# A change to a kernel

A Trainium2 kernel in Tile for eight cores. Each change is traced through the code before it is run; then its result is given, and at the end why.

## The inputs

From the reference program:

~~~python
D_MODEL = 1024
BATCH = 1
SEQ = 512
DEPTH = 2
CHUNK = 64
Q_BLOCK = 128
NORM_EPS = 1e-6
ROPE_THETA = 500000.0
A_HEADS = 8
A_KV_HEADS = 2
A_HEAD_DIM = 64
IDX_HEADS = 4
IDX_DIM = 64
TOPK_MAX = 256
ROT_DIM = A_HEAD_DIM // 4
B_HEADS = 8
B_HEAD_DIM = 64
B_LEFT_CHUNKS = 8
B_MAX_REL = 128
C_HEADS = 4
C_HEAD_DIM = 128
C_CONV = 4
A_WIDTH = A_HEADS * A_HEAD_DIM
A_KV_WIDTH = A_KV_HEADS * A_HEAD_DIM
B_WIDTH = B_HEADS * B_HEAD_DIM
C_WIDTH = C_HEADS * C_HEAD_DIM
BRANCH_WIDTH = 512
N_BRANCH = 3
IN_SPLITS = (A_WIDTH, A_KV_WIDTH, A_KV_WIDTH, IDX_HEADS * IDX_DIM, IDX_DIM, IDX_HEADS, A_WIDTH,
             B_WIDTH, B_WIDTH, B_WIDTH, B_WIDTH,
             C_WIDTH, C_WIDTH, C_WIDTH, C_HEADS, C_HEADS, C_WIDTH, C_WIDTH,
             N_BRANCH * D_MODEL)
IN_WIDTH = sum(IN_SPLITS)
kernel_name = 'hybrid_dsa_chunkattn_mlstm_block'
_drawn_inputs = setup_float32
def setup_float32(seed: int = 0) -> dict:
    key = jax.random.key(0)
    ks = jax.random.split(key, 13)
    f32 = jnp.float32
    x = jax.random.normal(ks[0], (BATCH, SEQ, D_MODEL), f32)
    norm_g = 1.0 + 0.01 * jax.random.normal(ks[1], (DEPTH, D_MODEL), f32)
    w_in = jax.random.normal(ks[2], (DEPTH, D_MODEL, IN_WIDTH), f32) * D_MODEL ** -0.5
    b_in = 0.01 * jax.random.normal(ks[3], (DEPTH, IN_WIDTH), f32)
    f_bias = jax.random.uniform(ks[4], (DEPTH, C_HEADS), f32, 3.0, 6.0)
    conv_w = jax.random.normal(ks[5], (DEPTH, C_CONV, 2 * C_WIDTH), f32) * C_CONV ** -0.5
    conv_b = 0.01 * jax.random.normal(ks[6], (DEPTH, 2 * C_WIDTH), f32)
    rel_bias = 0.1 * jax.random.normal(ks[7], (DEPTH, B_HEADS, 2 * B_MAX_REL + 1), f32)
    c_norm_w = 1.0 + 0.01 * jax.random.normal(ks[8], (DEPTH, C_WIDTH), f32)
    w_branch = jax.random.normal(ks[9], (DEPTH, N_BRANCH, BRANCH_WIDTH, D_MODEL), f32) * BRANCH_WIDTH ** -0.5
    w_out = jax.random.normal(ks[10], (DEPTH, D_MODEL, D_MODEL), f32) * D_MODEL ** -0.5
    final_g = 1.0 + 0.01 * jax.random.normal(ks[11], (D_MODEL,), f32)
    return {'x': x, 'norm_g': norm_g, 'w_in': w_in, 'b_in': b_in, 'f_bias': f_bias, 'conv_w': conv_w,
            'conv_b': conv_b, 'rel_bias': rel_bias, 'c_norm_w': c_norm_w, 'w_branch': w_branch,
            'w_out': w_out, 'final_g': final_g}
def setup_float32(seed=0):
    import zlib
    import numpy as np
    out = dict(_drawn_inputs(seed))
    spreads = {}
    factors = {'norm_g': 4.762, 'conv_b': 8.0, 'rel_bias': 8.0, 'c_norm_w': 8.0, 'final_g': 5.656}
    for name, (base, spread) in spreads.items():
        noise = np.random.default_rng([zlib.crc32(name.encode()), seed]).standard_normal(out[name].shape)
        drawn = base * np.exp(spread * noise) if base else spread * noise
        out[name] = __import__('jax').numpy.asarray(drawn.astype(out[name].dtype))
    for name, factor in factors.items():
        out[name] = (out[name] * factor).astype(out[name].dtype)
    return out
def setup_inputs():
    return {k: jnp.asarray(v).astype(jnp.bfloat16) for k, v in setup_float32(0).items()}
~~~

## The kernel

This version passes the check below. Parts that the changes do not touch are left out, as marked.

~~~python
import numpy as np
from concourse import mybir
import concourse.bass as bass
from concourse.kernels.custom_comms.mesh import tile_mesh_allgather_device, tile_mesh_alltoall_device
G8 = [list(range(8))]
ALL = ("core_a", "core_b", "hbm")
BF = mybir.dt.bfloat16
F16 = mybir.dt.float16
F32 = mybir.dt.float32
ALU = mybir.AluOpType
ACT = mybir.ActivationFunctionType
# ... lines 12 to 17 stand in the diff
        "rel_bias": (None, ALL, None),
        "f_bias": (None, ("core_a", "core_b")),
        "c_norm_w": (None, ("core_a", "core_b")),
    }
def _consts():
    half = 8
    inv = 1.0 / (500000.0 ** (np.arange(half, dtype=np.float32) * np.float32(2.0) / np.float32(16)))
    ang = np.arange(512, dtype=np.float32)[:, None] * inv[None, :].astype(np.float32)
    cos, sin = np.cos(ang).T.astype(np.float32), np.sin(ang).T.astype(np.float32)
    ch = np.ones((64, 512), np.float32)
    sh = np.zeros((64, 512), np.float32)
    ch[0:8] = cos; ch[8:16] = cos
    sh[0:8] = sin; sh[8:16] = sin
    cosq = np.concatenate([ch, np.ones((64, 512), np.float32)], 0)
    sinq = np.concatenate([sh, np.zeros((64, 512), np.float32)], 0)
    rot = np.zeros((128, 128), np.float32)
# ... lines 34 to 37 left out
    ident = np.eye(128, dtype=np.float32)
    antid = ident[::-1].copy()
    k = np.arange(128)
    upper = (k[:, None] <= k[None, :]).astype(np.float32)
    ones = np.ones((128, 128), np.float32)
    pair = ((k[:, None] % 64) == (k[None, :] % 64)).astype(np.float32)
    packed = np.concatenate([cosq, sinq, pair, ident, antid, upper, ones, rot], 1)
    ci = np.stack([np.concatenate([ch, ch], 0)[:, 64 * c:64 * c + 64] for c in range(8)])
    si = np.stack([np.concatenate([sh, sh], 0)[:, 64 * c:64 * c + 64] for c in range(8)])
    own = np.concatenate([ci, si], 2)
    bm = np.zeros((2, 128, 4, 256), np.float32)
    for hf in range(2):
        for j in range(4):
            s = 128 * j + k[:, None]
            l = 256 * hf + np.arange(256)[None, :]
            bm[hf, :, j, :] = np.where(s <= l, 0.0, 1e9)
# ... lines 54 to 59 stand in the diff
def kernel(tc, ins, outs):
    nc = tc.nc
    out = outs[0]
    packed, own, bmv, admv = _consts()
    c_packed = nc.inline_tensor(packed, name="cpacked")
# ... lines 65 to 71 left out
    V, S, P, T = nc.vector, nc.scalar, nc.gpsimd, nc.tensor
    with tc.sbuf_pool(name="cst", bufs=1) as cp, tc.sbuf_pool(name="wt", bufs=2) as wp, \
            tc.sbuf_pool(name="wb", bufs=1) as wbp, tc.sbuf_pool(name="wk", bufs=1) as sp, \
            tc.sbuf_pool(name="wk2", bufs=2) as sp2, tc.psum_pool(name="ps", bufs=8) as pp:
        def bank(dtype=F32, shape=(128, 512)):
            return pp.tile(list(shape), dtype, name="ps", tag="ps")
        BRW = 1948
# ... lines 79 to 82 left out
        GN0 = wp.tile([128, 512], BF, name="GN")
        def load_gn(t, src, eng):
            for e in range(2):
                eng.dma_start(out=t[64 * e:64 * e + 64, :], in_=src[512 * e:512 * e + 512].partition_broadcast(64))
        load_gn(GN0, ins["norm_g"][0], nc.gpsimd)
        PK = cp.tile([128, 512], F32, name="PK")
        PKE = cp.tile([128, 256], F32, name="PKE")
        nc.sync.dma_start(out=PKE[:], in_=c_packed[:, 1024:1280])
        PAIR, ID32 = [PKE[:, 128 * i:128 + 128 * i] for i in range(2)]
        ANT, UPP, ONE32, ROT = [PK[:, 128 * i:128 + 128 * i] for i in range(4)]
        ONEB = cp.tile([128, 128], BF, name="ONEB")
        V.memset(ONEB[:], 1.0)
        ZB = cp.tile([128, 128], BF, name="ZB")
        V.memset(ZB[:], 0.0)
        MH = cp.tile([128, 1], F32, name="MH")
        V.memset(MH[:], -0.5)
        wj = cp.tile([128, 1], F32, name="wj")
        S.activation(out=wj[:], in_=MH[:], func=ACT.Exp)
        ZER = cp.tile([128, 1], F32, name="ZER")
        V.memset(ZER[:], 0.0)
        BR = cp.tile([128, BRW], BF, name="BR")
# ... lines 104 to 113 stand in the diff
        COSI, SINI = OWN[:, 0:64], OWN[:, 64:128]
        BT = cp.tile([128, 512], BF, name="BT")
        P.memset(BT[64:128, 448:512], NEG)
        ID16 = cp.tile([128, 128], F16, name="ID16")
        VT = cp.tile([128, 4, 260], F16, name="VT")
        P.memset(VT[:, :, 256:257], 1.0)
        CX = [cp.tile([128, 515], F16, name=f"cx{g}") for g in range(2)]
        for g in range(2):
            P.memset(CX[g][:, 0:3], 0.0)
        ANTB = cp.tile([128, 128], BF, name="ANTB")
        def late_consts():
            D = nc.sync.dma_start
            D(out=ADM[:], in_=c_adm[bass.ds(pid, 1), :, :].rearrange("o p f -> (o p) f"))
            D(out=BM[:], in_=c_bm[bass.ds(half, 1), :, :].rearrange("o p f -> (o p) f"))
# ... lines 128 to 134 stand in the diff
            w = ins["w_in"][l]
            b = ins["b_in"][l]
            D = nc.sync.dma_start
            if l:
                W["GN"] = wp.tile([128, 512], BF, name="GN")
                load_gn(W["GN"], ins["norm_g"][l], nc.sync)
            else:
                W["GN"] = GN0
            WI = wp.tile([128, 8, 388], BF, name="WI", bufs=1)
            for h in range(2):
                D(out=WI[:, 4 * h:4 * h + 4, 0:320], in_=w[512 * h:512 * h + 512, 768:1088].rearrange("(k p) c -> p k c", p=128))
            D(out=WI[:, :, 320:388], in_=w[:, 1024:1092].rearrange("(k p) c -> p k c", p=128))
            if l == 0:
                D(out=PK[:], in_=c_packed[:, 1280:1792])
                D(out=OWN[:], in_=c_own[bass.ds(pid, 1), :, :].rearrange("o p f -> (o p) f"))
                D(out=CS[:], in_=c_packed[0:16, 0:1024])
            R0 = BR[0:1, :]
            D(out=R0[:, 1176:1496], in_=b[768:1088].unsqueeze(0))
            D(out=R0[:, 1496:1564], in_=b[1024:1092].unsqueeze(0))
            WQ = wp.tile([128, 8, 384], BF, name="WQ", bufs=1)
            WV = wp.tile([128, 8, 258], BF, name="WV", bufs=1)
            WC = wp.tile([128, 8, 512], BF, name="WC", bufs=1)
            WG = wp.tile([128, 8, 384], BF, name="WG", bufs=1)
            FB = wp.tile([128, 1], BF, name="FB")
            CV = wp.tile([128, 12], BF, name="CV")
            RB = wp.tile([1, 257], BF, name="RB")
            CN = wp.tile([128, 128], BF, name="CN")
            W.update(WI=WI, WQ=WQ, WV=WV, WC=WC, WG=WG, FB=FB, CV=CV, RB=RB, CN=CN)
            def sl(dst, lo, hi, g, off, n, which=None):
                src = w[:, lo:hi].rearrange("(k p) (g c) -> p k g c", p=128, g=g)
                for i in (range(g) if which is None else which):
                    D(out=dst(i), in_=src[:, :, i, bass.ds(off, n)])
# ... lines 167 to 172 stand in the diff
            sl(lambda i: WQ[:, :, 128 * i + 64:128 * i + 128], 1604, 2628, 2, pid * 64, 64, [0])
            rw(64, (4, 264), b[1604:3652], 4, pid * 64, 64)
            sl(lambda i: WQ[:, :, 128:192], 512, 768, 2, kvh * 64, 64, [0])
            rw(128, (3, 264), b[3652:5188], 3, hc * 128, 128)
            sl(lambda i: WQ[:, :, 128 * i + 64:128 * i + 128], 1604, 2628, 2, pid * 64, 64, [1])
            rw(784, (2, 1), b[5188:5196], 2, hc, 1)
            D(out=FB[:], in_=ins["f_bias"][l].partition_broadcast(128))
# ... lines 180 to 185 stand in the diff
                sl(lambda i: WV[:, :, 256 + i:257 + i], 5188, 5196, 2, hc, 1)
            def rest2():
                rw(920, (2, 128), b[5196:6220], 2, hc * 128, 128)
                D(out=CV[:, 8:10], in_=ins["conv_b"][l].rearrange("(g c) -> c g", g=2)[bass.ds(hc * 128, 128), :])
                for g in range(2):
                    D(out=CV[:, 4 * g:4 * g + 4], in_=ins["conv_w"][l].rearrange("k (g c) -> c g k", g=2)[bass.ds(hc * 128, 128), g, :])
                sl(lambda i: WC[:, :, 128 * i:128 * i + 128], 3652, 5188, 3, hc * 128, 128, [0, 1])
                for dh in range(2):
                    D(out=R0[:, 1564 + 192 * dh:1564 + 192 * dh + 192].rearrange("o (n c) -> o n c", n=3),
# ... lines 195 to 200 stand in the diff
                gsrc = w[:, 6220:9292].rearrange("(k p) (n d c) -> p k n d c", p=128, n=3, d=2)
                for dh in range(2):
                    for n in range(3):
                        D(out=WG[:, :, 192 * dh + 64 * n:192 * dh + 64 * n + 64],
                          in_=gsrc[:, :, n, dh, bass.ds(pid * 64, 64)])
            return rest1
        def load_tail(l, W):
            D = nc.sync.dma_start
            WAB = wbp.tile([128, 8, 1024], BF, name="WAB")
            WCB = wbp.tile([128, 4, 1024], BF, name="WCB")
            WO = wbp.tile([128, 8, 1024], BF, name="WO")
            W.update(WAB=WAB, WCB=WCB, WO=WO)
            def part(i):
# ... lines 214 to 224 left out
            return part
        WARM = ONEB[:, 0:1].to_broadcast([128, 512])
        def warm(n):
            psw = bank()
            for _ in range(n):
                T.matmul(psw[:], ONEB[:], WARM, start=True, stop=True)
        def rstd_of(x, nw=0):
# ... lines 232 to 234 left out
            ss = sp2.tile([128, 1], F32, name="ss")
            S.activation(out=junk[:], in_=x, func=ACT.Square, accum_out=ss[:])
            ps = bank()
            T.matmul(ps[:, 0:1], PAIR, ss[:], start=True, stop=True)
            ms = sp2.tile([128, 1], F32, name="ms")
            V.tensor_scalar(out=ms[:], in0=ps[:, 0:1], scalar1=1.0 / 1024, scalar2=EPS, op0=ALU.mult, op1=ALU.add)
            rs = sp2.tile([128, 1], F32, name="rs")
# ... lines 242 to 259 stand in the diff
            pat = "R p h f -> S p R h f" if hl_n == 2 else "R p f -> S p R f"
            with tc.collective(replica_groups=G8, shared_outs=dst, sems=4, stream="h") as cc:
                inc = [cc.remote_dma_broadcast_einops(dst[b], src[b], remote_sem=cc.sems[b], repeat=pat) for b in range(4)]
                for b in range(4):
                    cc.wait_inc(cc.sems[b], inc[b], acquire=[dst[b]])
            return hown, hT
        cur = []
        def stage(n):
            if cur:
                cur.pop().__exit__(None, None, None)
            if n:
                c = nc.named_scope(n)
                c.__enter__()
                cur.append(c)
        def layer(l, W, Wn, x_cur, rest, tail):
            NHL = 2 if l == 0 else 1
            stage("norm")
            hown, hT = norm_T(x_cur[:], W["GN"], NHL)
            KT = [(b, e, hl) for b in range(4) for e in range(2) for hl in range(NHL)]
            KO = [(b, e, hl) for hl in range(2) for b in range(4) for e in range(2)]
            def rhs_all(b, e, hl):
                return hT[b][:, :, hl, 64 * e:64 * e + 64]
            def lhs_chunk(R, b, e, hl, n=1):
                return hT[b][:, R:R + n, hl, 64 * e:64 * e + 64] if n > 1 else hT[b][:, R, hl, 64 * e:64 * e + 64]
            stage("idx")
            BV = sp2.tile([128, 16], F32, name="BV")
# ... lines 286 to 308 stand in the diff
                for i, (b, e, hl) in enumerate(KO):
                    T.matmul(ps[:, o:o + 64], W["WI"][:, 4 * e + b, 128 * g:128 * g + 128],
                             hown[:, b, hl, 64 * e:64 * e + 64], start=i == 0, stop=False)
                T.matmul(ps[:, o:o + 64], BR[:, 1176 + 128 * g:1304 + 128 * g], ONEB[:, 0:64], start=False, stop=True)
            def irope(a, b):
                n = b - a
                psr = bank()
                T.matmul(psr[:, 0:64 * n], ROT, xi[:, a:b].rearrange("p g t -> p (g t)"), start=True, stop=True)
                V.tensor_tensor(out=xr[:, a:b], in0=xi[:, a:b], in1=COSI.unsqueeze(1).to_broadcast([128, n, 64]), op=ALU.mult)
                V.tensor_tensor(out=xs[:, a:b], in0=psr[:, 0:64 * n].rearrange("p (g t) -> p g t", g=n),
                                in1=SINI.unsqueeze(1).to_broadcast([128, n, 64]), op=ALU.mult)
                V.tensor_tensor(out=xr[:, a:b], in0=xr[:, a:b], in1=xs[:, a:b], op=ALU.add)
            iproj(2, psk, 0)
            S.copy(out=xi[:, 2], in_=psk[:, 0:64])
            iproj(0, psi, 0)
            irope(2, 3)
            tile_mesh_allgather_device(tc, ikT[:], xr[:, 2, :], "R p f -> S p R f", replica_groups=G8, stream="k")
# ... lines 326 to 342 stand in the diff
            stage("colb")
            psb = bank()
            cols = [0, 264, 792, 128, 392]
            for i, c in enumerate(cols):
                T.matmul(psb[:, i:i + 1], BR[:, c:c + 128], ONEB[:, 0:1], start=True, stop=True)
            BC = sp2.tile([128, 16], F32, name="BC")
            BCH = sp2.tile([128, 16], F32, name="BCH")
            V.tensor_copy(out=BC[:, 0:5], in_=psb[:, 0:5])
            V.tensor_scalar(out=BCH[:, 0:5], in0=psb[:, 0:5], scalar1=0.5, scalar2=None, op0=ALU.mult)
            V.tensor_scalar(out=BC[:, 0:1], in0=BC[:, 0:1], scalar1=0.125, scalar2=None, op0=ALU.mult)
            def proj(Wt, c0, n=128):
                ps = bank()
                for i, (b, e, hl) in enumerate(KT):
                    T.matmul(ps[0:n, :], Wt[:, 4 * e + b, c0:c0 + n], rhs_all(b, e, hl), start=i == 0, stop=i == len(KT) - 1)
                return ps
            x32s, qk = [], [None, None]
            def qk_evac(g, ps):
                x32 = sp.tile([128, 512], F32, name="x32", tag=("TA", "MB")[g])
                S.activation(out=x32[:], in_=ps[:], func=ACT.Identity, bias=BC[:, g:g + 1], scale=0.125 if g == 0 else 1.0)
                x32s.append(x32)
            def qk_rope(g):
# ... lines 364 to 371 left out
                P.tensor_tensor(out=x32[0:16, :], in0=t1[:], in1=t2[:], op=ALU.add)
            def qk_fin(g):
                stage("qkp")
                x32 = x32s[g]
                hi = sp.tile([128, 512], F16, name=f"hi{g}")
                S.copy(out=hi[:], in_=x32[:])
                qk[g] = (hi,)
                if NHL == 2:
                    lo = sp.tile([128, 512], F16, name=f"lo{g}")
                    P.tensor_tensor(out=lo[:], in0=x32[:], in1=hi[:], op=ALU.subtract)
                    qk[g] = (hi, lo)
            IF = sp.tile([128, 4, 2], F32, name="IF")
            def vproj(j):
                stage("vproj")
                ps = bank()
                for i, (b, e, hl) in enumerate(KT):
                    for a in range(2):
                        T.matmul(ps[64 * a:64 * a + 64, 0:258], lhs_chunk(2 * j + a, b, e, hl), W["WV"][:, 4 * e + b, :], start=i == 0, stop=False)
                for a in range(2):
# ... lines 391 to 420 stand in the diff
            def tk(n):
                for _ in range(n):
                    next(tkg, None)
            def need(k1, k2):
                tk(k1 if l == 0 else k2)
            def strip():
                ER = wp.tile([1, 640], BF, name="ER", bufs=1)
                RB = W["RB"]
                S.copy(out=ER[:, 0:384], in_=RB[:, 256:257].to_broadcast([1, 384]))
                rb_rev = bass.AP(RB[:].tensor, RB[:, 255:256].offset, [list(RB[:].ap[0]), [-1, 255]])
                S.copy(out=ER[:, 384:639], in_=rb_rev)
                scr = nc.dram_tensor(f"bscr{l}", [1, 640], BF)
                nc.sync.dma_start(out=scr[:, 0:639], in_=ER[:, 0:639])
                nc.sync.dma_start(out=BT[0:64, :], in_=bass.AP(scr, 0, [[1, 64], [1, 512]]))
                nc.sync.dma_start(out=BT[64:128, 0:448], in_=bass.AP(scr, 64, [[1, 64], [1, 448]]))
            stage("qkp")
            qk_evac(0, proj(W["WQ"], 0))
            stage("qkp")
            def kproj():
                stage("qkp")
                qk_evac(1, proj(W["WQ"], 128))
            if l == 0:
                kproj()
            for h in (1, 0, 3, 2):
# ... lines 445 to 452 stand in the diff
            vproj(1)
            stage("qkp")
            qk_rope(1)
            vproj(2)
            vproj(3)
# ... lines 458 to 460 left out
            def c_evac(g, ps):
                x16 = CX[g]
                S.activation(out=x16[:, 3:515], in_=ps[:], func=ACT.Identity, bias=BC[:, 3 + g:4 + g])
                if g == 0:
                    xo = sp.tile([128, 259], F16, name="cxo")
                    P.tensor_copy(out=xo[:], in_=x16[:, bass.ds(half * 256, 259)])
                    x16 = xo
                x16s.append(x16)
            cqk = []
            def c_conv(g):
# ... lines 471 to 473 left out
                for kk in range(4):
                    T.matmul(ps2[:, 0:N], dgs[4 * g + kk][:], x16[:, kk:kk + N], start=kk == 0, stop=kk == 3)
                th = sp2.tile([128, 512], F32, name="th")
                S.activation(out=th[:, 0:N], in_=ps2[:, 0:N], func=ACT.Tanh, scale=0.5, bias=BVH[:, g:g + 1])
                y5 = sp2.tile([128, 512], F32, name="y5")
                S.activation(out=y5[:, 0:N], in_=ps2[:, 0:N], func=ACT.Identity, bias=BVH[:, 2 + g:3 + g],
                             scale=0.5 * (128 ** -0.5 if g == 0 else 1.0))
                r16 = sp.tile([128, 512], F16, name=f"cr{g}")
                P.tensor_tensor(out=th[:, 0:N], in0=th[:, 0:N], in1=y5[:, 0:N], op=ALU.mult)
                P.tensor_tensor(out=r16[:, 0:N], in0=th[:, 0:N], in1=y5[:, 0:N], op=ALU.add)
                cqk.append(r16)
            stage("cproj")
            ps = proj(W["WC"], 0)
            stage("cstat")
            fg = sp.tile([128, 4], F32, name="fg")
            V.tensor_scalar(out=fg[:], in0=IF[:, :, 1], scalar1=FBC[:, 0:1], scalar2=None, op0=ALU.add)
            fa = sp.tile([128, 4], F32, name="fa")
            V.scalar_tensor_tensor(out=fa[:], in0=fg[:], scalar=-1.0, in1=fg[:], op0=ALU.mult, op1=ALU.min)
            c_evac(0, ps)
            S.activation(out=fa[:], in_=fa[:], func=ACT.Exp)
# ... lines 494 to 499 stand in the diff
            ps = proj(W["WC"], 128)
            c_evac(1, ps)
            stage("cstat")
            lf = sp.tile([128, 4], F32, name="lf")
            V.scalar_tensor_tensor(out=lf[:], in0=fg[:], scalar=0.0, in1=fa[:], op0=ALU.min, op1=ALU.subtract)
            lx = sp.tile([128, 4], F32, name="lx")
            V.memset(lx[:, 0:1], 0.0)
            V.tensor_tensor_scan(out=lx[:, 1:4], data0=ZER[:].to_broadcast([128, 3]), data1=lf[:, 0:3], initial=0.0, op0=ALU.add, op1=ALU.add)
# ... lines 508 to 510 left out
            psF = bank()
            T.matmul(psF[:, 0:4], UPP, lf[:], start=True, stop=False)
            T.matmul(psF[:, 0:4], ONE32, lx[:], start=False, stop=True)
# ... lines 514 to 516 left out
            V.tensor_tensor(out=GC[:], in0=IF[:, :, 0], in1=FC[:], op=ALU.subtract)
# ... lines 518 to 522 left out
            def oz(i2):
# ... lines 524 to 530 left out
                th = sp2.tile([128, 256], F32, name="tho")
# ... lines 532 to 550 left out
            P.tensor_copy(out=FO[:], in_=FC[:, bass.ds(half * 2, 2)])
            EW = sp.tile([128, 4, 256], F32, name="EW")
            for j in range(4):
                P.tensor_scalar(out=EW[:, j, :], in0=MO[:], scalar1=GC[:, j:j + 1], scalar2=None, op0=ALU.subtract)
            for jj in range(2):
                P.tensor_tensor(out=EW[:, 2 * jj:2 * jj + 2, :], in0=EW[:, 2 * jj:2 * jj + 2, :],
                                in1=BM[:, 512 * jj:512 * jj + 512].rearrange("p (a f) -> p a f", a=2), op=ALU.add)
            oz(1)
            stage("zg")
            psz = proj(W["WQ"], 256)
            SZ = sp.tile([128, 512], F32, name="SZ")
            thz = sp2.tile([128, 512], F32, name="th")
            S.activation(out=thz[:], in_=psz[:], func=ACT.Tanh, scale=0.5, bias=BCH[:, 2:3])
            z5 = sp2.tile([128, 512], F32, name="y5")
            S.activation(out=z5[:], in_=psz[:], func=ACT.Identity, scale=0.5, bias=BCH[:, 2:3])
            P.tensor_tensor(out=thz[:], in0=thz[:], in1=z5[:], op=ALU.mult)
            P.tensor_tensor(out=SZ[:], in0=thz[:], in1=z5[:], op=ALU.add)
            strip()
# ... lines 569 to 575 stand in the diff
                jk = sp2.tile([128, 128], F32, name="jk", tag="hh", bufs=1)
                V.scalar_tensor_tensor(out=jk[:], in0=MO[:, 128 * i:128 * i + 128], scalar=1.0, in1=ID32,
                                       op0=ALU.mult, op1=ALU.mult, accum_out=FL[:, i:i + 1])
            V.tensor_tensor(out=FL[:], in0=FL[:], in1=FO[:], op=ALU.add)
            V.tensor_scalar(out=FL[:], in0=FL[:], scalar1=-1.0, scalar2=80.0, op0=ALU.mult, op1=ALU.min)
            S.activation(out=FL[:], in_=FL[:], func=ACT.Exp)
            GDT = F32 if l == 0 else F16
            GS = sp.tile([128, 8, 192], GDT, name="GS")
            GR = sp.tile([128, 8, 192], GDT, name="GR")
            def gates():
                for s2 in range(4):
                    ps = bank()
                    for ss_ in range(2):
                        stage("gates")
                        R = 2 * s2 + ss_
                        for i, (b, e, hl) in enumerate(KT):
                            for dh in range(2):
                                T.matmul(ps[64 * dh:64 * dh + 64, 192 * ss_:192 * ss_ + 192], lhs_chunk(R, b, e, hl), W["WG"][:, 4 * e + b, 192 * dh:192 * dh + 192], start=i == 0, stop=False)
                        for dh in range(2):
                            T.matmul(ps[64 * dh:64 * dh + 64, 192 * ss_:192 * ss_ + 192], ONEB[:, 0:64], BR[:, 1564 + 192 * dh:1756 + 192 * dh], start=False, stop=True)
                        if ss_ == 1:
                            S.activation(out=GS[:, 2 * s2:2 * s2 + 2, :].rearrange("p s f -> p (s f)"), in_=ps[:, 0:384], func=ACT.Tanh, scale=0.5)
                            if s2 == 3:
                                tile_mesh_alltoall_device(tc, GR[:], GS[:], replica_groups=G8, stream="g")
                        yield
            gg = gates()
            def gt(n=1):
# ... lines 603 to 608 stand in the diff
                ps = bank()
                for a in range(2):
                    j = 2 * jj + a
                    T.matmul(ps[:, 256 * a:256 * a + 256], cqk[1][:, 128 * j:128 * j + 128], cqk[0][:, 0:256], start=True, stop=True)
                V.tensor_tensor(out=PC[:, 2 * jj:2 * jj + 2, :], in0=ps[:].rearrange("p (a f) -> p a f", a=2),
                                in1=EW[:, 2 * jj:2 * jj + 2, :], op=ALU.mult)
            ABs = [sp.tile([128, 8, 64], F16, name="AB")] * 2
            ABR = [sp.tile([128, 8, 64], F16, name="ABR")] * 2
            combos = [(0, 0), (0, 1), (1, 0)] if NHL == 2 else [(0, 0)]
            qhl, khl = qk
            psO = []
            prs = {}
            def S_pe(br, i):
                stage("att")
                o = 64 * br
                Wd = 128 * (i + 1)
# ... lines 625 to 636 stand in the diff
                Wd = 128 * (i + 1)
                ps = prs[br, i]
                nm = sp2.tile([128, 1], F32, name="nm", bufs=4)
                V.tensor_reduce(out=nm[:], in_=ps[:, 0:Wd], axis=AX.X, op=ALU.max, negate=True)
                pr = sp2.tile([128, 512], F16, name="pr", bufs=3)
                sm = sp2.tile([128, 1], F32, name="sm", bufs=4)
                S.activation(out=pr[:, 0:Wd], in_=ps[:, 0:Wd], func=ACT.Exp, bias=nm[:], accum_out=sm[:])
                prs[br, i] = (pr, sm)
            def Nx(br, i):
                stage("att")
                Wd = 128 * (i + 1)
                pr, sm = prs[br, i]
                V.reciprocal(out=sm[:], in_=sm[:])
                V.tensor_scalar(out=pr[:, 0:Wd], in0=pr[:, 0:Wd], scalar1=sm[:], scalar2=None, op0=ALU.mult)
            def Tx(br, i):
                stage("att")
                Wd = 128 * (i + 1)
                pr, sm = prs[br, i]
# ... lines 655 to 668 left out
            YC = sp.tile([128, 4, 64], F16, name="YC")
            YCR = sp.tile([128, 8, 64], F16, name="YCR")
            def ctail():
# ... lines 672 to 684 left out
                for i2 in range(2):
                    V.scalar_tensor_tensor(out=hh[:, i2], in0=psNv[:, i2, 0:128], scalar=dn[:, i2:i2 + 1], in1=OG[:, i2, :], op0=ALU.mult, op1=ALU.mult)
# ... lines 687 to 690 left out
                rr = sp2.tile([128, 2], F32, name="rr")
                V.tensor_scalar(out=rr[:], in0=mv[:, :, 1], scalar1=EPS, scalar2=None, op0=ALU.add)
                P.tensor_tensor(out=rr[:], in0=rr[:], in1=MH[:].to_broadcast([128, 2]), op=ALU.pow)
                yield
                stage("catt")
                for i2 in range(2):
                    V.tensor_scalar(out=hh[:, i2], in0=hh[:, i2], scalar1=mv[:, i2, 0:1], scalar2=rr[:, i2:i2 + 1], op0=ALU.subtract, op1=ALU.mult)
                P.tensor_tensor(out=hh[:], in0=hh[:], in1=ZG[:], op=ALU.mult)
                yield
                yield
                stage("catt")
                psT = bank()
                for i2 in range(2):
# ... lines 704 to 711 stand in the diff
            S_pe(*tiles[0])
            S_ev(*tiles[0])
            next(ct, None)
            S_pe(*tiles[1])
            S_ev(*tiles[1])
# ... lines 717 to 725 left out
                    PV(*tiles[k - 1])
                if k < 4:
                    next(ct, None)
                gt(1)
            PV(*tiles[7])
# ... lines 731 to 741 stand in the diff
            tmp = {}
            def br_mul(n, psn):
                stage("post")
                t = sp.tile([128, 512], F32, name=f"mt{n}", tag=("TA", "TC", "TD")[n])
                V.scalar_tensor_tensor(out=t[:].rearrange("p (r j) -> p r j", r=8), in0=gv[:, n], scalar=1.0,
                                       in1=psn[:].rearrange("p (r j) -> p r j", r=8), op0=ALU.add, op1=ALU.mult)
                tmp[n] = t
            stage("post")
            psC, psB, psA = bank(), bank(), bank()
            for h in range(4):
                for dh in range(2):
                    T.matmul(psC[64 * dh:64 * dh + 64, :], YC[:, h, :], W["WCB"][:, h, 512 * dh:512 * dh + 512], start=h == 0, stop=h == 3)
            br_mul(2, psC)
            psM = bank()
            T.matmul(psM[:], ZB[:], WARM, start=True, stop=False, skip_group_check=True)
# ... lines 757 to 781 left out
            for q in range(2):
                S.mul(out=mT[:, 2 * q:2 * q + 2, 0, :], in_=psMv[:, 2 * q:2 * q + 2], mul=0.5)
                if NHL == 2:
                    V.scalar_tensor_tensor(out=mT[:, 2 * q:2 * q + 2, 1, :], in0=psMv[:, 2 * q:2 * q + 2], scalar=0.5, in1=mT[:, 2 * q:2 * q + 2, 0, :], op0=ALU.mult, op1=ALU.subtract)
            psX = bank()
            for hl in range(NHL):
                for b in range(4):
                    for dh in range(2):
                        for eh in range(2):
                            T.matmul(psX[64 * eh:64 * eh + 64, :], mT[:, b, hl, 64 * dh:64 * dh + 64],
                                     W["WO"][:, 4 * dh + b, 512 * eh:512 * eh + 512],
                                     start=hl == 0 and b == 0 and dh == 0, stop=hl == NHL - 1 and b == 3 and dh == 1)
            xn = cp.tile([128, 512], F32, name=f"x{l + 1}", tag="xc", bufs=2)
            V.tensor_tensor(out=xn[:], in0=psX[:], in1=x_cur[:], op=ALU.add)
            return xn
        def body(Ws, x_cur):
            rest = load_a(0, Ws[0])
            late_consts()
# ... lines 800 to 806 stand in the diff
            rs = rstd_of(x2[:])
            ob = sp.tile([128, 512], BF, name="ob", tag="xbob")
            V.scalar_tensor_tensor(out=ob[:], in0=x2[:], scalar=rs[:], in1=GF[:], op0=ALU.mult, op1=ALU.mult)
            EV = sp.tile([128, 2, 8, 256], BF, name="EV", tag="hH")
# ... lines 811 to 819 left out
        x_cur = cp.tile([128, 512], F32, name="x0", tag="xc", bufs=2)
        S.copy(out=x_cur[:], in_=xb[:])
        with tc.manual_schedule(engines={SP, mybir.EngineType.PE, mybir.EngineType.DVE, mybir.EngineType.Activation}):
            body([{}, {}], x_cur)
~~~

## The check

Each version is built for the chip and then run in the instruction-level simulator with its race detector on. The run must end, and the outputs must be finite and agree with the reference within bounds. A version can fail by a data race, a semaphore race, a deadlock, NaN or inf, wrong values, a read of memory that it has not written, or a refusal by the build. The simulator fills memory that was never written with NaN and refuses most reads of bytes that still belong to an earlier tile. Tile gives a tile its slot at its first write; tiles of one tag take their slots in the order in which the code first writes them, while other ready work may be reordered; a deadlock over slots is found when the kernel is built.

## Change 1, to the kernel above

~~~diff
--- before.py
+++ after.py
@@ -12,6 +12,7 @@
 AX = mybir.AxisListType
 EPS = 1e-6
 NEG = -1e30
+BIG = float(2.0 ** 100)
 def input_shard_spec():
     return {
         "x": (None, ALL, None),
@@ -54,6 +55,8 @@
     adm = np.zeros((8, 64, 512), np.float32)
     for c in range(8):
         adm[c, :, 64 * (c + 1):] = NEG
+    adm = adm.reshape(8, 64, 2, 256).transpose(0, 2, 1, 3).reshape(8, 128, 256)
+    adm = np.concatenate([adm, np.where(adm < 0, -2 * BIG, -BIG)], 2)
     import ml_dtypes
     b16 = ml_dtypes.bfloat16
     return packed, own, bm.reshape(2, 128, 1024).astype(b16), adm.astype(b16)
@@ -104,10 +107,11 @@
         P.memset(BR[:], 0.0)
         YCS = cp.tile([128, 8, 64], F16, name="YCS")
         P.memset(YCS[:], 0.0)
-        ISH = cp.tile([64, 2, 128], BF, name="ISH")
+        ISH = cp.tile([128, 2, 128], BF, name="ISH")
+        SWAP = cp.tile([128, 128], F32, name="SWAP")
         P.memset(ISH[:], 0.0)
         OWN = cp.tile([128, 128], F32, name="OWN")
-        ADM = cp.tile([64, 512], BF, name="ADM")
+        ADM = cp.tile([128, 512], BF, name="ADM")
         CS = cp.tile([16, 1024], F32, name="CS")
         COSQ, SINQ = CS[:, 0:512], CS[:, 512:1024]
         BM = cp.tile([128, 1024], BF, name="BM")
@@ -128,7 +132,9 @@
             P.tensor_copy(out=ID16[:], in_=ID32)
             P.tensor_copy(out=ANTB[:], in_=ANT)
             for a in range(2):
-                P.tensor_copy(out=ISH[:, a, 64 * a:64 * a + 64], in_=ID32[0:64, 0:64])
+                for f in range(2):
+                    P.tensor_copy(out=ISH[64 * f:64 * f + 64, a, 64 * a:64 * a + 64], in_=ID32[64 * f:64 * f + 64, 64 * f:64 * f + 64])
+            P.tensor_tensor(out=SWAP[:], in0=PAIR, in1=ID32, op=ALU.subtract)
         def gate(dst, src):
             S.copy(out=dst, in_=src)
         def load_a(l, W):
@@ -167,6 +173,8 @@
             def rw(dst, n, src, g, off, c):
                 D(out=R0[:, dst:dst + n[0] * n[1]].rearrange("o (g c) -> o g c", g=n[0])[:, :, 0:c],
                   in_=src.rearrange("(o g c) -> o g c", o=1, g=g)[:, :, bass.ds(off, c)])
+            if l:
+                gate(WQ[0:1, 0, 0:1], W["src"])
             rw(0, (2, 792), b[0:2184], 2, pid * 64, 64)
             sl(lambda i: WQ[:, :, 0:64], 0, 512, 1, pid * 64, 64)
             rw(264, (2, 264), b[512:768], 2, kvh * 64, 64)
@@ -180,6 +188,8 @@
             def rest1(stage):
                 if stage == 1:
                     return rest2()
+                if stage == 2:
+                    return rest3()
                 sl(lambda i: WV[:, :, 0:64], 512, 768, 2, kvh * 64, 64, [1])
                 sl(lambda i: WV[:, :, 64:128], 2628, 3652, 2, pid * 64, 64, [0])
                 sl(lambda i: WV[:, :, 128:256], 3652, 5188, 3, hc * 128, 128, [2])
@@ -195,6 +205,7 @@
                       in_=b[6220:9292].rearrange("(o n d c) -> o n d c", o=1, n=3, d=2)[:, :, dh, bass.ds(pid * 64, 64)])
                 D(out=RB[:], in_=ins["rel_bias"][l, :, :])
                 D(out=CN[:], in_=ins["c_norm_w"][l].partition_broadcast(128))
+            def rest3():
                 sl(lambda i: WC[:, :, 256 + 128 * i:384 + 128 * i], 5196, 6220, 2, hc * 128, 128)
                 sl(lambda i: WQ[:, :, 256:320], 1092, 1604, 1, pid * 64, 64)
                 sl(lambda i: WQ[:, :, 320:384], 2628, 3652, 2, pid * 64, 64, [1])
@@ -242,18 +253,22 @@
             P.tensor_tensor(out=rs[:], in0=ms[:], in1=MH[:], op=ALU.pow)
             return rs
         def norm_T(x, GN, hl_n):
+            h = sp.tile([128, 512], F32, name="h32", tag="TA")
+            V.tensor_tensor(out=h[:], in0=x, in1=GN[:], op=ALU.mult)
             rs = rstd_of(xb[:] if hl_n == 2 else x, 8 if hl_n == 2 else 3)
             warm(4)
-            h = sp.tile([128, 512], F32, name="h32", tag="TA")
-            V.scalar_tensor_tensor(out=h[:], in0=x, scalar=rs[:], in1=GN[:], op0=ALU.mult, op1=ALU.mult)
+            dgr = sp.tile([128, 128], F32, name="dgr")
+            V.tensor_scalar(out=dgr[:], in0=ID32, scalar1=rs[:], scalar2=None, op0=ALU.mult)
             ps = bank()
             for b in range(4):
-                T.transpose(ps[:, 128 * b:128 * b + 128], h[:, 128 * b:128 * b + 128], ID32)
+                T.matmul(ps[:, 128 * b:128 * b + 128], h[:, 128 * b:128 * b + 128], dgr[:], start=True, stop=True)
             warm(2)
             hown = sp.tile([128, 4, 2, 128], F16, name="hown")
             psv = ps[:].rearrange("p (b f) -> p b f", b=4)
-            S.copy(out=hown[:, :, 0, :], in_=psv)
-            V.tensor_tensor(out=hown[:, :, 1, :], in0=psv, in1=hown[:, :, 0, :], op=ALU.subtract)
+            for q in range(2):
+                S.copy(out=hown[:, 2 * q:2 * q + 2, 0, :], in_=psv[:, 2 * q:2 * q + 2])
+            for q in range(2):
+                V.tensor_tensor(out=hown[:, 2 * q:2 * q + 2, 1, :], in0=psv[:, 2 * q:2 * q + 2], in1=hown[:, 2 * q:2 * q + 2, 0, :], op=ALU.subtract)
             hT = [sp.tile([128, 8, 2, 128], F16, name=f"hT{b}") for b in range(4)]
             dst = [t[:] if hl_n == 2 else t[:, :, 0, :] for t in hT]
             src = [hown[:, b] if hl_n == 2 else hown[:, b, 0] for b in range(4)]
@@ -286,23 +301,23 @@
             BVH = sp2.tile([128, 16], F32, name="BVH")
             dgs = []
             FBC = sp2.tile([128, 1], F32, name="FBC")
-            def conv_consts():
+            def conv_consts(part):
+                if part:
+                    for g in range(2):
+                        for kk in range(4):
+                            dg = sp.tile([128, 128], F16, name=f"dg{g}{kk}")
+                            S.activation(out=dg[:], in_=ID16[:], func=ACT.Copy, scale=BV[:, 4 * g + kk:4 * g + kk + 1])
+                            dgs.append(dg)
+                    return
                 S.copy(out=BV[:, 0:10], in_=W["CV"][:, 0:10])
                 S.mul(out=BVH[:, 0:2], in_=BV[:, 8:10], mul=0.5)
                 S.mul(out=BVH[:, 2:3], in_=BV[:, 8:9], mul=0.5 * 128 ** -0.5)
                 S.mul(out=BVH[:, 3:4], in_=BV[:, 9:10], mul=0.5)
                 S.copy(out=FBC[:], in_=W["FB"][:])
-                for g in range(2):
-                    for kk in range(4):
-                        dg = sp.tile([128, 128], F16, name=f"dg{g}{kk}")
-                        S.activation(out=dg[:], in_=ID16[:], func=ACT.Copy, scale=BV[:, 4 * g + kk:4 * g + kk + 1])
-                        dgs.append(dg)
-            if l == 1:
-                conv_consts()
             xi = sp.tile([128, 3, 64], F32, name="xi")
             xr = sp.tile([128, 3, 64], F32, name="xr")
             xs = sp.tile([128, 3, 64], F32, name="xs")
-            iw = sp.tile([64, 4], F32, name="iw")
+            iw = sp.tile([128, 4], F32, name="iw")
             ikT = sp.tile([128, 8, 64], F32, name="ikT")
             psk, psi, psw = bank(), bank(), bank()
             def iproj(g, ps, o):
@@ -326,17 +341,22 @@
             iproj(1, psi, 64)
             S.copy(out=xi[:, 0:2], in_=psi[:, 0:128].rearrange("p (g t) -> p g t", g=2))
             for i, (b, e, hl) in enumerate(KO):
-                T.matmul(psw[0:64, 0:4], hown[:, b, hl, 64 * e:64 * e + 64], W["WI"][:, 4 * e + b, 384:388],
-                         start=i == 0, stop=False)
-            T.matmul(psw[0:64, 0:4], ONEB[:, 0:64], BR[:, 1560:1564], start=False, stop=True)
+                for f in range(2):
+                    T.matmul(psw[64 * f:64 * f + 64, 0:4], hown[:, b, hl, 64 * e:64 * e + 64], W["WI"][:, 4 * e + b, 384:388],
+                             start=i == 0, stop=False)
+            for f in range(2):
+                T.matmul(psw[64 * f:64 * f + 64, 0:4], ONEB[:, 0:64], BR[:, 1560:1564], start=False, stop=True)
             irope(0, 2)
-            S.mul(out=iw[:], in_=psw[0:64, 0:4], mul=1.0 / 16)
+            S.mul(out=iw[:], in_=psw[:, 0:4], mul=1.0 / 16)
             if l == 0:
                 gate(W["WV"][0:1, 0, 0:1], hT[0][0:1, 0, 0, 0:1])
                 rest(0)
                 gate(W["WC"][0:1, 0, 0:1], ikT[0:1, 0, 0:1])
                 rest(1)
+                rest(2)
             else:
+                gate(W["WG"][0:1, 0, 0:1], ikT[0:1, 0, 0:1])
+                rest(2)
                 gate(W["WCB"][0:1, 0, 0:1], ikT[0:1, 0, 0:1])
                 for i in range(5):
                     tail(i)
@@ -391,30 +411,53 @@
                     T.matmul(ps[64 * a:64 * a + 64, 0:258], ONEB[:, 0:64], BR[:, 528:786], start=False, stop=True)
                 S.copy(out=VT[:, j, 0:256], in_=ps[:, 0:256])
                 S.copy(out=IF[:, j, :], in_=ps[:, 256:258])
-            sc = sp.tile([64, 512], F32, name="sc")
+            sc = sp.tile([128, 256], F32, name="sc")
             def score(h):
                 stage("score")
                 o = 64 * (h % 2)
                 psl = bank()
-                T.matmul(psl[0:64, :], xr[o:o + 64, h // 2, :], ikT[o:o + 64].rearrange("p r t -> p (r t)"), start=True, stop=True)
-                rl = sp2.tile([128, 512], F32, name="rl", tag="th")
-                S.activation(out=rl[0:64], in_=psl[0:64, :], func=ACT.Relu)
-                V.scalar_tensor_tensor(out=sc[:], in0=rl[0:64], scalar=iw[:, h:h + 1], in1=ADM[:] if h == 1 else sc[:], op0=ALU.mult, op1=ALU.add)
-            MK = sp.tile([64, 8, 512], BF, name="MK", tag="MK")
+                for f in range(2):
+                    T.matmul(psl[64 * f:64 * f + 64, 0:256], xr[o:o + 64, h // 2, :], ikT[o:o + 64, 4 * f:4 * f + 4].rearrange("p r t -> p (r t)"), start=True, stop=True)
+                rl = sp2.tile([128, 256], F32, name="rl", tag="th")
+                S.activation(out=rl[:], in_=psl[:, 0:256], func=ACT.Relu)
+                V.scalar_tensor_tensor(out=sc[:], in0=rl[:], scalar=iw[:, h:h + 1], in1=ADM[:, 0:256] if h == 1 else sc[:], op0=ALU.mult, op1=ALU.add)
+            MK = sp.tile([128, 8, 256], BF, name="MK", tag="MK")
             def topk():
-                wk_ = sp.tile([64, 512], F32, name="wk_")
+                wk_ = sp.tile([128, 256], F32, name="wk_")
+                LST = sp.tile([128, 128], F32, name="LST")
                 for r in range(16):
                     stage("topk")
-                    m8 = sp2.tile([64, 8], F32, name="m8")
                     src = sc if r == 0 else wk_
-                    V.max(out=m8[:], in_=src[:])
-                    V.match_replace(out=wk_[:], in_to_replace=m8[:], in_values=src[:], imm_value=-3e38)
+                    V.max(out=LST[:, 8 * r:8 * r + 8], in_=src[:])
                     if r < 15:
+                        V.match_replace(out=wk_[:], in_to_replace=LST[:, 8 * r:8 * r + 8], in_values=src[:], imm_value=-3e38)
                         yield
                 stage("topk")
-                msk = sp.tile([64, 512], BF, name="msk")
-                V.tensor_scalar(out=wk_[:], in0=wk_[:], scalar1=-2e38, scalar2=NEG, op0=ALU.is_gt, op1=ALU.mult)
-                V.tensor_tensor(out=msk[:], in0=wk_[:], in1=ADM[:], op=ALU.min)
+                psS = bank()
+                T.matmul(psS[:, 0:128], SWAP[:], LST[:], start=True, stop=True)
+                yield
+                stage("topk")
+                rev = bass.AP(psS[:].tensor, psS[:, 127:128].offset, [list(psS[:].ap[0]), [-1, 128]])
+                mx = sp.tile([128, 128], F32, name="mx")
+                V.tensor_tensor(out=mx[:], in0=rev, in1=LST[:], op=ALU.max)
+                tau = sp.tile([128, 1], F32, name="tau")
+                V.tensor_reduce(out=tau[:], in_=mx[:], axis=AX.X, op=ALU.min)
+                CG = sp.tile([128, 2], F32, name="CG")
+                V.scalar_tensor_tensor(out=mx[:], in0=LST[:], scalar=tau[:], in1=ONE32, op0=ALU.is_gt, op1=ALU.mult, accum_out=CG[:, 0:1])
+                V.scalar_tensor_tensor(out=wk_[:], in0=sc[:], scalar=tau[:], in1=ONE32[:, 0:1].to_broadcast([128, 256]), op0=ALU.is_equal, op1=ALU.mult, accum_out=CG[:, 1:2])
+                psn = bank()
+                T.matmul(psn[:, 0:1], PAIR, CG[:, 0:1], start=True, stop=False)
+                T.matmul(psn[:, 0:1], SWAP[0:64, :], CG[0:64, 1:2], start=False, stop=True)
+                yield
+                stage("topk")
+                cum = sp2.tile([128, 256], F32, name="cum", tag="th")
+                V.tensor_tensor_scan(out=cum[:], data0=ZER[:].to_broadcast([128, 256]), data1=wk_[:], initial=0.0, op0=ALU.add, op1=ALU.add)
+                nn = sp.tile([128, 1], F32, name="nn")
+                V.tensor_scalar(out=nn[:], in0=psn[:, 0:1], scalar1=-1.0, scalar2=128.0, op0=ALU.mult, op1=ALU.add)
+                V.scalar_tensor_tensor(out=wk_[:], in0=cum[:], scalar=nn[:], in1=wk_[:], op0=ALU.is_le, op1=ALU.mult)
+                V.scalar_tensor_tensor(out=wk_[:], in0=sc[:], scalar=tau[:], in1=wk_[:], op0=ALU.is_gt, op1=ALU.add)
+                msk = sp.tile([128, 256], BF, name="msk")
+                V.scalar_tensor_tensor(out=msk[:], in0=wk_[:], scalar=BIG, in1=ADM[:, 256:512], op0=ALU.mult, op1=ALU.add)
                 tile_mesh_allgather_device(tc, MK[:], msk[:], "R p f -> S p R f", replica_groups=G8, stream="m")
                 yield
             tkg = topk()
@@ -445,8 +488,8 @@
                 score(h)
             if l == 1:
                 kproj()
-            if l == 0:
-                conv_consts()
+            conv_consts(0)
+            conv_consts(1)
             vproj(0)
             stage("qkp")
             qk_rope(0)
@@ -494,6 +537,7 @@
             S.activation(out=fa[:], in_=fa[:], func=ACT.Ln, bias=1.0)
             hH = sp.tile([128, 4, 4, NHL, 128], F16, name="hH", tag="hH")
             for b in range(4):
+                S.copy(out=hH[0:1, b, 0, 0, 0:1], in_=xr[0:1, 0, 0:1])
                 P.tensor_copy(out=hH[:, b], in_=hT[b][:, bass.ds(half * 4, 4), 0:NHL, :])
             need(2, 2)
             stage("cproj")
@@ -569,7 +613,7 @@
             stage("cstat")
             for jj in range(2):
                 S.activation(out=EW[:, 2 * jj:2 * jj + 2], in_=EW[:, 2 * jj:2 * jj + 2], func=ACT.Exp, scale=-1.0)
-            tk(16)
+            tk(16 if l == 0 else 2)
             stage("cstat")
             FL = sp.tile([128, 2], F32, name="FL")
             for i in range(2):
@@ -603,6 +647,7 @@
                 for _ in range(n):
                     next(gg, None)
             gt(4)
+            tk(16)
             stage("catt")
             PC = sp.tile([128, 4, 256], F16, name="PC")
             for jj in range(2):
@@ -625,12 +670,18 @@
                 ps = bank()
                 if br == 1:
                     T.matmul(ps[:, 0:Wd], ANTB[:], BT[:, 512 - Wd:512], start=True, stop=False)
-                else:
-                    for a in range(2):
-                        T.matmul(ps[:, 0:Wd], ISH[:, a, :], MK[:, 2 * i + a, 0:Wd], start=a == 0, stop=False)
                 for ci_, (x, y) in enumerate(combos):
                     T.matmul(ps[:, 0:Wd], qhl[x][o:o + 64, 128 * i:128 * i + 128], khl[y][o:o + 64, 0:Wd],
-                             start=False, stop=ci_ == len(combos) - 1)
+                             start=br == 0 and ci_ == 0, stop=br == 1 and ci_ == len(combos) - 1, skip_group_check=br == 0)
+                if br == 0:
+                    nf = 2 if Wd > 256 else 1
+                    for f in range(nf):
+                        w_ = min(256, Wd - 256 * f)
+                        for a in range(2):
+                            T.matmul(ps[:, 256 * f:256 * f + w_], ISH[64 * f:64 * f + 64, a, :], MK[64 * f:64 * f + 64, 2 * i + a, 0:w_],
+                                     start=False, stop=(f == 1 or nf == 1) and a == 1, skip_group_check=True)
+                    if nf == 2:
+                        T.matmul(ps[:, 0:Wd], ZB[0:64, :], WARM[0:64, 0:Wd], start=False, stop=True, skip_group_check=True)
                 prs[br, i] = ps
             def S_ev(br, i):
                 stage("att")
@@ -704,8 +755,6 @@
                     T.transpose(psT[:, 128 * i2:128 * i2 + 128], hh[:, i2], ID32)
                 V.tensor_copy(out=YCS[:, bass.ds(half * 4, 4), :], in_=psT[:, 0:256].rearrange("p (s t) -> p s t", s=4))
                 tile_mesh_alltoall_device(tc, YCR[:], YCS[:], replica_groups=G8, stream="c")
-                ycv = YCR[:].rearrange("p (h two) t -> p h two t", two=2)
-                P.tensor_tensor(out=YC[:], in0=ycv[:, :, 0, :], in1=ycv[:, :, 1, :], op=ALU.add)
                 yield
             ct = ctail()
             psO.append(bank())
@@ -731,11 +780,15 @@
             gt(8)
             V.tensor_tensor(out=ABs[0][:].rearrange("p s t -> p (s t)"), in0=psO[0][:], in1=SZ[:], op=ALU.mult)
             tile_mesh_alltoall_device(tc, ABR[0][:], ABs[0][:], replica_groups=G8, stream="ab")
+            ycv = YCR[:].rearrange("p (h two) t -> p h two t", two=2)
+            V.tensor_tensor(out=YC[:], in0=ycv[:, :, 0, :], in1=ycv[:, :, 1, :], op=ALU.add)
             stage("post")
             if l == 0:
                 for i in range(5):
                     tail(i)
+                Wn["src"] = ABs[0][0:1, 0, 0:1]
                 rest_n = load_a(1, Wn)
+                Wn["rest"] = rest_n
                 rest_n(0)
                 rest_n(1)
             gv = GR[:].rearrange("p r (n j) -> p n r j", n=3)
@@ -800,7 +853,7 @@
             tail0 = load_tail(0, Ws[0])
             x1 = layer(0, Ws[0], Ws[1], x_cur, rest, tail0)
             tail1 = load_tail(1, Ws[1])
-            x2 = layer(1, Ws[1], None, x1, None, tail1)
+            x2 = layer(1, Ws[1], None, x1, Ws[1]["rest"], tail1)
             GF = sp.tile([128, 512], BF, name="GF", tag="OG")
             stage(None)
             load_gn(GF, ins["final_g"], nc.sync)
~~~

### Trace

1. Hunks in order.
 - `BIG` = 2^100. `adm` is folded to (8,128,256), then concatenated to (8,128,512).
 - `ISH` grows to [128,2,128], `ADM` becomes [128,512], and `SWAP` [128,128] F32 is new; all are built in the constants code.
 - `load_a` gains a `gate` on WQ for layer 1, and `rest2` is split into `rest2` and `rest3`.
 - `norm_T` scales by a diagonal matmul (`dgr`), and the evacuation is halved.
 - `conv_consts` is split and moved; `iw` and `psw` cover 128 partitions; `rest(2)` is added with a WG gate.
 - `sc`, `MK`, `wk_` and `msk` are folded; topk becomes a two-list merge with `LST`, `mx`, `tau`, `CG`, `nn`, `cum`, `psS` and `psn`.
 - A one-element copy into `hH`, and the `tk` counts.
 - `S_pe` mask matmuls after the scores, plus a `ZB` matmul; the `YC` add moves from P to V; `Ws[1]["rest"]` is passed.

2. Constants. Row 64f+t of `ADM[:, 0:256]` holds adm[t, 256f+s]; the other half is -BIG, or -2·BIG where inadmissible. Powers of two are exact in bf16. The load `"o p f -> (o p) f"` gives [128,512], which matches the tile. `PAIR - ID32` has a one only at k = j±64, so SWAP exchanges halves. ISH rows 64f..64f+63 hold an identity at columns 64a..64a+63, after the `P.memset`. All bytes are written.

3. Gated loads. Is `W["src"]` set before it is read? `Wn["src"] = ABs[0][0:1, 0, 0:1]` stands before `load_a(1, Wn)`, and layer 0 skips the gate by `if l:`. The gate is the first write of layer 1's WQ (bufs=1). The printed layer-0 uses of WQ, the last being `proj(W["WQ"], 256)`, were emitted earlier, so the slot can free. `rest3` for layer 1 runs after `gate(W["WG"]...)`, which waits on ikT; ikT depends on WI and on neither WG nor WQ. No cycle. `Wn["rest"]` exists when `Ws[1]["rest"]` is evaluated, because layer 0 has returned by then. WC columns 256:512 and WQ columns 256:384 arrive through tracked DMAs before `oz` and `proj(WQ,256)`.

4. `norm_T`. ps[c,t] = sum over p of h[p,c]·diag(rs)[p,t] = h[t,c]·rs[t], equal to the transpose of the scaled rows. `h` (tag TA) is now written before `rstd_of`. Does `junk` there share TA? Its allocation is in left-out lines, so no finding rests on it. The split subtracts follow the copies of the same halves.

5. Index weights. `psw` is written by f=0 at partitions 0-63 and by f=1 at 64-127. Each `start` clears its own quadrants, by the zero-region rule in the Trainium skill's PSUM page, so the two groups are independent. `S.mul` reads 128 written rows. `conv_consts(0)` and `(1)` now run after the scores; their readers `BVH`, `dgs` and `FBC` come later still.

6. `score`. For h=1, o=64: both matmuls use rows 64-127, ranks 0-3 go to partitions 0-63 and ranks 4-7 to 64-127, 256 columns each. `sc[64f+t, s]` is the score of key 256f+s. This fits the ADM layout.

7. Merge. Each half lists its 128 largest, descending. max(A[i], B[127-i]) is the top-128 multiset of the union, and its minimum is tau. The partner half forms the same set reversed, so tau agrees. The SWAP product has one nonzero term per sum and finite values (-1e30 at worst; -3e38 replacements cannot enter the list, since 120 of 256 are replaced before the last round). `rev` starts at column 127 with step -1 for 128 elements, inside the 128 written. Only one input is in PSUM.

8. Ties. Every value above tau is in some LST, so PAIR·CG0 is the full count. `SWAP[0:64, :]` sends first-half equal counts to rows 64-127 and zeros to rows 0-63. nn = 128 minus these; `cum <= nn` keeps the earliest equals. Mask: selected and admissible gives 0, unselected -BIG, inadmissible -BIG or -2·BIG. For the first query chunk tau = -1e30 and 64 admissible keys are above it: they are kept, and the selected inadmissible ones get -BIG, whose exponential is 0. Finite and right.

9. Generator count. Fifteen yields in the loop, then three more; the allgather lies before the 18th. Layer 0 makes at least 16+16 pulls. Layer 1 makes 2+16 = 18 besides the `need` calls. The gather is issued before `S_pe(*tiles[0])`. `gt(4)` takes two banks, both evacuated; eight banks suffice here. `cum` shares tag th (2 slots) and is written and read within one segment. The folded MK saves 4096 bytes per partition, more than SWAP, LST, mx and dgr add (512 each).

10. `S_pe`, br=0. i=0: Wd=128, nf=1. i=2: Wd=384, f=1 has w_=128. i=3: w_=256 twice. The first score matmul starts the whole 0:Wd, and later ones add where bits are set. ISH and MK both start at 64f, and rank 2i+a places query chunk a at columns 64a. `ZB[0:64]` adds zero over 0:Wd with `stop=True`.

11. Do row tiles clash? At i=2 and 3, f=0 uses rows 0-63, f=1 uses rows 64-127, then ZB rows 0-63, all into one bank and the same quadrants. The PSUM page warns that writes from different row tiles may run together and collide, and queue order alone does not cover that. The TensorE page says MATMULs start and complete in program order, but that does not cancel the warning. On silicon this is a real exposure: columns 256:Wd are written from rows 0-63 (scores), then rows 64-127. Whether the check models concurrency inside the array is not shown. All these matmuls stand on one in-order queue and the reader waits on the last, so a detector working by engine order sees them ordered. This suspicion stays open.

12. `hH` copy: element [0,b,0,0,0] is written by ACT from a finite xr, then overwritten by the P copy of the whole `hH[:, b]`, a tracked write-after-write. It only holds the copy back.

13. `YC`. The add follows the generator's `tile_mesh_alltoall_device(tc, YCR...)`, and that segment is the one which formerly held the add. V waits on an exchange already issued, and psC reads YC afterwards. F16 inputs in SBUF are legal on V.

14. Weighing. Arithmetic, layouts, generator counts and gates all close. The riskiest new access is the f=1 mask matmul from rows 64-127 into the bank the rows 0-63 matmuls write (step 11). Queue order on one engine covers it for a detector that orders by engine; a bank-conflict report there would be the first failure. The placement of `junk` is the second unknown. The forecast is a pass, with a data race as the main alternative.

Verdict before the run: it passes the check (chance of passing: 62 in 100).

### Result

The version failed with a data race.

~~~text
concourse.bass_interp.WorkerRaceCondition: Worker process crashed during simulation: 1 (exit code 1), 2 (exit code 1), 3 (exit code 1), 4 (exit code 1), 6 (exit code 1), 7 (exit code 1)
Worker 1 raised bass_rust.PsumBankConflict: PSUM bank conflict (core 0): PE WRITE(ps_1260) and the earlier PE WRITE(ps_1260) both use PSUM bank 7, partitions 0-31, and nothing orders them: the earlier instruction is PE instruction #1205 and engine PE is only synchronized with PE instructions through #1095. PSUM collision: two Tensor Engine matmuls from different row tiles (stationary operands at SBUF partitions 0 and 64, tiling mode 64x128) write the same PSUM bank quadrant (partitions 0-127 and 0-127) without ordering. The PE array runs different row tiles of one tiling mode concurrently; on  [cut]
Prior Instruction I-1265 :  PE Matmult out=[dt.float32@ps_1260_set:[[512, 128], [1, 256]]] in=[dt.bfloat16@MK_416_set+1792:[[2048, 64], [1, 256]], dt.bfloat16@ISH_142_set+128:[[256, 64], [1, 128]]] start_tensor_calc=False stop_tensor_calc=False tile_size=(64, 128) tile_position=(0, 0) ldweights=False  layer=timed_kernel/att
Current Instruction I-1266 :  PE Matmult out=[dt.float32@ps_1260_set+256:[[512, 128], [1, 256]]] in=[dt.bfloat16@MK_416_set+132608:[[2048, 64], [1, 256]], dt.bfloat16@ISH_142_set+16384:[[256, 64], [1, 128]]] start_tensor_calc=False stop_tensor_calc=False tile_size=(64, 128) tile_position=(64, 0) ldweights=False  layer=timed_kernel/att
Prior Instruction Traceback:
File "kernel.py", line 876, in kernel
body([{}, {}], x_cur)
File "kernel.py", line 854, in body
x1 = layer(0, Ws[0], Ws[1], x_cur, rest, tail0)
File "kernel.py", line 769, in layer
S_pe(*tiles[k + 2])
File "kernel.py", line 681, in S_pe
~~~

## Trying a fix

Step 11 found this: I-1265 (rows 0-63) and I-1266 (rows 64-127) both write `ps_1260`, bank 7. The repair needs full-height mask matmuls: four zero-padded `ISH` blocks and full `ZB`. No second 64-row tile remains, and the mask stays last. The message is cut after "on".

~~~diff
--- before.py
+++ after.py
@@ -108,5 +108,5 @@
         YCS = cp.tile([128, 8, 64], F16, name="YCS")
         P.memset(YCS[:], 0.0)
-        ISH = cp.tile([128, 2, 128], BF, name="ISH")
+        ISH = cp.tile([128, 4, 128], BF, name="ISH")
         SWAP = cp.tile([128, 128], F32, name="SWAP")
         P.memset(ISH[:], 0.0)
@@ -134,5 +134,5 @@
             for a in range(2):
                 for f in range(2):
-                    P.tensor_copy(out=ISH[64 * f:64 * f + 64, a, 64 * a:64 * a + 64], in_=ID32[64 * f:64 * f + 64, 64 * f:64 * f + 64])
+                    P.tensor_copy(out=ISH[64 * f:64 * f + 64, 2 * f + a, 64 * a:64 * a + 64], in_=ID32[64 * f:64 * f + 64, 64 * f:64 * f + 64])
             P.tensor_tensor(out=SWAP[:], in0=PAIR, in1=ID32, op=ALU.subtract)
         def gate(dst, src):
@@ -679,8 +679,8 @@
                         w_ = min(256, Wd - 256 * f)
                         for a in range(2):
-                            T.matmul(ps[:, 256 * f:256 * f + w_], ISH[64 * f:64 * f + 64, a, :], MK[64 * f:64 * f + 64, 2 * i + a, 0:w_],
+                            T.matmul(ps[:, 256 * f:256 * f + w_], ISH[:, 2 * f + a, :], MK[:, 2 * i + a, 0:w_],
                                      start=False, stop=(f == 1 or nf == 1) and a == 1, skip_group_check=True)
                     if nf == 2:
-                        T.matmul(ps[:, 0:Wd], ZB[0:64, :], WARM[0:64, 0:Wd], start=False, stop=True, skip_group_check=True)
+                        T.matmul(ps[:, 0:Wd], ZB[:], WARM[:, 0:Wd], start=False, stop=True, skip_group_check=True)
                 prs[br, i] = ps
             def S_ev(br, i):
~~~

After the 64-row scores, only 128-row matmuls write the bank. The br=1 path already mixes full-height and 64-row writes in one bank and passed, though in the opposite order. The unused half of MK meets zeros and is finite, so the sums keep their values. ISH grows by 512 bytes per partition, less than the folded MK frees. The main risk is a second fault later in layer 0 or in layer 1, which this run never reached. Chance of passing: 82 in 100.

The patched version passed the check.

The patched version passed the check; it was not run on a chip. The run confirms the three-hunk patch as a whole and tests no hunk alone, so it does not prove that `ZB` had to become full-height. The patch cures the fault: for br=0 only the score matmuls stay 64 rows high. No other printed place shows the slip.

## Why change 1 failed

The deciding rule is in the Trainium skill's PSUM page: different row tiles may not write one bank and quadrant at the same time, and software must order them. Queue order does not, and disjoint columns do not help. Before the change `ISH` and `MK` had 64 partitions and the br=0 scores used rows 0-63, so every br=0 write into the bank came from one row tile. The page reports error 1004 on trn2 for such writes at four or more fp32 columns, so a run on a chip is exposed to the same fault.

The trace in hindsight. Step 11 found the row tiles, cited the rule that queue order is not enough and then, though it left the suspicion open, wrote: "a detector working by engine order sees them ordered". That was assumed. The page it cited also gives a measured error for such writes, so it already pointed to a failure. Step 14 named this access as the riskiest and a report there as the first failure, but let queue order cover it and forecast a pass.

Step 11's list also holds a second crossing: the `ZB` matmul at rows 0-63 follows the f=1 pair. No run shows it reported; the patched version makes it full-height.

Step 7's count of 120 replaced out of 256 stands: 15 rounds of 8. Step 9's 4096 bytes saved by folding `MK` is right: 8192 against 4096 per partition.

To carry over. When a change splits a contraction across partition halves, list the operand start partitions of every matmul into each PSUM bank. Two row tiles of one tiling mode writing the same bank and quadrant need ordering beyond the PE queue, even at disjoint columns.
